# A change to a kernel

A Trainium2 kernel in raw Bass. Each change is traced through the code before it is run; then its result is given, and at the end why.

## The inputs

From the reference program:

~~~python
D_MODEL = 1024
BATCH = 1
SEQ = 1024
DEPTH = 2
DEC_BATCH = 8
DEC_SEQ = 8
PAST_LEN = 1024
PAGE_SIZE = 128
HEAD_DIM = 64
NSA_HEADS = 8
NSA_KV_HEADS = 2
NSA_GROUP = NSA_HEADS // NSA_KV_HEADS
NSA_WIDTH = NSA_HEADS * HEAD_DIM
KV_WIDTH = NSA_KV_HEADS * HEAD_DIM
NSA_COLS = NSA_WIDTH + 6 * KV_WIDTH + 3 * NSA_HEADS
RWKV_HEADS = 8
RWKV_WIDTH = RWKV_HEADS * HEAD_DIM
MIX_WIDTH = NSA_WIDTH + RWKV_WIDTH
DECAY_LORA = 64
ICLR_LORA = 64
GATE_LORA = 128
RW_COLS = 3 * RWKV_WIDTH + DECAY_LORA + ICLR_LORA + GATE_LORA
RW_SPLITS = (RWKV_WIDTH, RWKV_WIDTH + DECAY_LORA, 2 * RWKV_WIDTH + DECAY_LORA,
             3 * RWKV_WIDTH + DECAY_LORA, 3 * RWKV_WIDTH + DECAY_LORA + ICLR_LORA)
IN_COLS = NSA_COLS + RW_COLS
CMP_BLOCK = 32
CMP_STRIDE = 16
CMP_HIDDEN = 256
SEL_BLOCK = 64
SEL_TOPK = 8
N_LOCAL_BLOCKS = 2
WINDOW = 256
QUERY_BLOCK = 128
D_FF = 2752
CONV_WIDTH = 3
ROPE_THETA = 10000.0
NORM_EPS = 1e-6
GN_EPS = 64e-5
NEG_BIG = -1e30
~~~

The reference program's inputs, by name, type and shape:

~~~text
x_prompt: float32 [1, 1024, 1024]
x_sample: float32 [8, 8, 1024]
cache_kv: float32 [2, 80, 128, 4, 2, 64]
page_table: int32 [8, 8]
state_win: float32 [2, 8, 256, 2, 2, 64]
state_wkv: float32 [2, 8, 8, 64, 64]
state_shift: float32 [2, 8, 1792]
state_conv: float32 [2, 8, 2, 2752]
norm_mix: float32 [2, 1024]
w_in: float32 [2, 1024, 3096]
cmp_pe: float32 [2, 2, 32, 64]
cmp_w1: float32 [2, 2, 2048, 256]
cmp_w2: float32 [2, 2, 256, 64]
rw_mu: float32 [2, 1792]
rw_w0: float32 [2, 512]
rw_w_b: float32 [2, 64, 512]
rw_a0: float32 [2, 512]
rw_a_b: float32 [2, 64, 512]
rw_g_b: float32 [2, 128, 512]
rw_k_k: float32 [2, 512]
rw_k_a: float32 [2, 512]
rw_r_k: float32 [2, 8, 64]
rw_gn_w: float32 [2, 512]
rw_gn_b: float32 [2, 512]
w_out: float32 [2, 1024, 1024]
norm_ffn: float32 [2, 1024]
ffn_w_gate: float32 [2, 1024, 2752]
ffn_w_up: float32 [2, 1024, 2752]
ffn_conv_w: float32 [2, 3, 2752]
ffn_conv_b: float32 [2, 2752]
ffn_w_down: float32 [2, 2752, 1024]
norm_final: float32 [1024]
~~~

## The kernel

This version passes the check below. Parts that the changes do not touch are left out, as marked.

~~~python
from contextlib import ExitStack, contextmanager
import itertools
import math
import numpy as np
import concourse.bass as bass
from concourse import mybir
F32 = mybir.dt.float32
F32R = mybir.dt.float32r
I32 = mybir.dt.int32
ALU = mybir.AluOpType
ACT = mybir.ActivationFunctionType
AX = mybir.AxisListType
P = 128
# ... lines 14 to 16 left out
SEQ = 1024
NB = 8
# ... lines 19 to 25 left out
R4 = 4
# ... lines 27 to 32 left out
NCH = SEQ // CH
# ... lines 34 to 36 left out
BANK = 512
# ... lines 38 to 117 left out
def clear(sp, sems):
    nums = sorted(s.num for s in sems)
    first = nums[0]
    for n, after in zip(nums, nums[1:] + [None]):
        if after != n + 1:
            sp.sem_clear(range(first, n + 1))
            first = after
# ... lines 125 to 132 left out
_NUMBER = itertools.count()
class Scope(ExitStack):
# ... lines 135 to 137 left out
    def sb(self, name, shape, dt=F32, side=None):
        return self.enter_context(self.nc.sbuf_tensor(f"{name}_{next(_NUMBER)}", shape, dt, side=side))
    def place(self, base, tiles):
        out = []
        for name, shape in tiles:
            out.append(self.nc.alloc_sbuf_tensor_at(f"{name}_{next(_NUMBER)}", shape, F32, offset=base))
            base += math.prod(shape[1:]) * 4
        return out
# ... lines 146 to 155 left out
def f32(ap):
    return ap.bitcast(F32)
# ... lines 158 to 173 left out
def projections(nc, ps, cst, cbuf, ptab, carried, l, first, first_in, qT, ksT, kwT, vs, vw, gate, wend, kcz, vcz, A, O, X):
# ... lines 175 to 180 left out
    with Scope(nc) as sc, stage(nc, names) as (
# ... lines 182 to 189 left out
        def rounded_at(name, shape, at):
            return nc.alloc_sbuf_tensor_at(f"{name}_{next(_NUMBER)}", shape, F32R, offset=at)
# ... lines 192 to 208 left out
        before, edge = TT * 32, 2 * NB * (NQ + 1)
# ... lines 210 to 233 left out
        SPANS = (0, 384, NT - 384)
# ... lines 235 to 237 left out
        def raw_piece(j):
            i, k, kt = pieces[j]
# ... lines 240 to 249 left out
        def load_piece(sp, j):
            i, k, kt = pieces[j]
# ... lines 252 to 311 left out
        def _(sp):
# ... lines 313 to 368 left out
        def _(pool):
            def split_piece(j):
                i, k0, kt = pieces[j]
# ... lines 372 to 439 left out
        def features_tensor(pe):
            for n, (hp, grp) in enumerate(UNITS):
# ... lines 442 to 458 left out
                at, c0 = 32 * grp, o - SPANS[grp]
# ... lines 460 to 464 left out
        def _(pe):
# ... lines 466 to 578 left out
        def _(act):
# ... lines 580 to 620 left out
        def nsa_vector(dve):
            minus_sin = turns_of[:, 0:before].rearrange("p (t c) -> p t c", c=32)
            dve.tensor_scalar(minus_sin, cs[:, :, 32:64], -1.0, None, ALU.mult).then_inc(ta_done, 1)
            for s in range(NSA_STEPS):
                if s < len(NSA_GROUPS) * TT:
# ... lines 626 to 631 left out
                    first, second = (tb[0:m, 2 * i:2 * i + 2, 0:heads * 32].rearrange("p e (h d) -> p e h d", h=heads) for i in range(2))
# ... lines 633 to 701 left out
        def _(dve):
# ... lines 703 to 728 left out
            dve.tensor_copy(pick[:, 6:8], cst["blk"][:, 63:65]).then_inc(picked, 1)
            for at in SPAN_ROWS:
                rows, own, next8 = slice(at, at + 16), slice(at, at + 8), slice(at + 8, at + 16)
                dve.tensor_reduce(lower[at:at + 32, :], cst["ident"][at:at + 32, next8], AX.X, ALU.add)
                m = dve.scalar_tensor_tensor(out=heads_at[rows, :], in0=cst["ident"][rows, own], scalar=-1.0, in1=cst["ident"][rows, next8], op0=ALU.mult, op1=ALU.subtract)
# ... lines 734 to 740 left out
            for i, f in enumerate(F_ORDER):
# ... lines 742 to 744 left out
                if i - 2 in K_TILES:
                    dve.wait_ge(sq_ready, K_TILES.index(i - 2) + 1)
# ... lines 747 to 751 left out
                dve.tensor_tensor(rq, rq, rs[:, SEQ:NT].rearrange("p (b q) -> p b q", b=NB), ALU.mult).then_inc(scaled, 1)
# ... lines 753 to 757 left out
                dve.tensor_tensor(xs, rsm[:, u, :, 0:NQ], rq, ALU.subtract).then_inc(mixed0, 1)
# ... lines 759 to 767 left out
                if i == nf - 2:
# ... lines 769 to 773 left out
                    dve.scalar_tensor_tensor(out=kr_two[0:96, :], in0=f32(kr_hi[0:96, :]), scalar=lower[0:96, :], in1=kr[0:96, :], op0=ALU.mult, op1=ALU.subtract).then_inc(recip_ready, 1)
                if 3 <= i < 7:
                    if i == 3:
                        dve.wait_ge(picked, 3)
                    for at in SPAN_ROWS:
                        hp = i - 3
                        m = dve.tensor_copy(wide[hp][at:at + 16, :].rearrange("p (h c) -> p h c", c=HD), bc(heads_at[at:at + 16, 2 * hp:2 * hp + 2], HD))
                    m.then_inc(picked, 1)
            alternate(nsa_vector(dve), features_vector(dve))
PAIRS = NCH // 2
SCAN_STEPS = 19 * PAIRS
# ... lines 785 to 790 stand in the diff
        if i <= LEAD:
            next(chunk)
        next(scan)
        while done * (SCAN_STEPS - LEAD) < SAMPLE_STEPS * (i - LEAD):
# ... lines 795 to 801 stand in the diff
    cache, kvrows, winr, state_win, os_d, const_d = A["cache"], O["kvrows"], X["winr"], A["state_win"], X["os"], A["const"]
# ... lines 803 to 809 stand in the diff
    chunk_names = ("e_state_in e_gmask_in e_masks_in e_gram e_masked e_rows e_rows_copied e_x_made e_x_added e_ct_ready e_y_done e_y_copied e_z_done e_x_done "
                   "e_am_ready e_rm_ready e_p1_done e_p1_copied e_u_done e_u_copied e_uvm_ready e_st_done e_out_done e_out_copied e_gv_done "
                   "e_gv_copied e_s_added e_s_ready e_at_ready e_kept e_through")
    LEVELS = 3
    with Scope(nc) as sc, stage(nc, f"{scan_names} {sample_names} {chunk_names}") as (block, *sems):
# ... lines 815 to 817 left out
         e_gv_copied, e_s_added, e_s_ready, e_at_ready, e_kept, e_through) = sems[len(sems) - len(chunk_names.split()):]
# ... lines 819 to 825 stand in the diff
        rows_in, ct_ready, x1_made, x1_added = (rows_in0, rows_in1), (ct0, ct1), (x1m0, x1m1), (x1a0, x1a1)
        y_done, y_copied, z_done, x_done = (yd0, yd1), (yc0, yc1), (zd0, zd1), (xd0, xd1)
# ... lines 828 to 835 stand in the diff
            ("sc_yo", [P, 4, 64]), ("sc_AM", [P, 2, 4, NB, CH]), ("sc_S8", [P, 4, NB, 64]), ("sc_masks", [P, sum(w for _, w in parts)])))
        earbk, evT = first
        eUVm = eAM[:, :, :, :, :].rearrange("p a h n t -> p (a h n t)").rearrange("p (n e h d) -> p n e h d", n=NB, e=2, h=4)
        eoff, o = {}, 0
        for name, w in parts:
# ... lines 841 to 847 stand in the diff
        vT = sc.sb("rc_vT", [P, 2, 2, 4, CH])
# ... lines 849 to 858 left out
        S = sc.sb("rc_S", [P, 2, 4, 64])
# ... lines 860 to 865 left out
        bias = sc.sb("sa_bias", [P, 4])
        hid = sc.sb("sa_hid", [P, 2, 2, 2, 64])
# ... lines 868 to 875 left out
        wsum = pT[:, 0:8, :].rearrange("p n t -> p (n t)")
# ... lines 877 to 881 left out
        top = sc.sb("sa_top", [64, 8])
# ... lines 883 to 891 left out
        BA, BB, BC, BD = (b * BANK for b in range(4, 8))
        def load_pair(sp, p):
            u = p % 2
            for s in range(2):
                c = 2 * p + s
                sp.dma_start(arbk[:, u, s], arbk_d[c].rearrange("p h (a t) -> p h a t", a=4)).then_inc(rows_in[u], 16)
                sp.dma_start(vT[:, u, s], xmT[8:12, :, c * CH:(c + 1) * CH].rearrange("h p t -> p h t")).then_inc(rows_in[u], 16)
        def load_rows(sp, b):
            u = b % 2
            if b == NB:
                for n in range(4):
                    sp.dma_start(kvp2[:, u, n, :], kvrows[l, n * 256:(n + 1) * 256, :].rearrange("(p e) n -> p (e n)", e=2)).then_inc(row_in[u], 16)
                return
            for p in range(PAGES):
                page = sp.value_load(ptab[0:1, b * PAGES + p:b * PAGES + p + 1], min_val=0, max_val=NPHYS - 1)
                sp.dma_start(kvp2[64 * (p % 2):64 * (p % 2) + 64, u, p // 2, :], cache[l, page]).then_inc(row_in[u], 16)
            sp.dma_start(wk2[:, u], state_win[l, b].rearrange("(h p) n -> p h n", p=P)).then_inc(row_in[u], 16)
            sp.dma_start(kn2[:, u, :], kvrows[l, SEQ + b * NQ:SEQ + (b + 1) * NQ, 256:512]).then_inc(row_in[u], 16)
            sp.dma_start(wn2[:, u, :], winr[SEQ + b * NQ:SEQ + (b + 1) * NQ, :]).then_inc(row_in[u], 16)
# ... lines 911 to 1291 left out
        def scan_vector(dve):
            for p in range(PAIRS):
# ... lines 1294 to 1323 left out
                for s in range(2):
# ... lines 1325 to 1335 left out
                    dve.tensor_tensor(S[:, 1 - s], S[:, 1 - s], wend[:, :, 2 * p + s:2 * p + s + 1].to_broadcast([P, 4, 64]), ALU.mult).then_inc(s_ready, 1)
# ... lines 1337 to 1341 left out
        def sample_sync(sp):
# ... lines 1343 to 1345 left out
            for c in range(NB + 1):
# ... lines 1347 to 1351 left out
                for n in range(7 if c == NB else 9):
# ... lines 1353 to 1360 stand in the diff
                    return
                for n in range(6):
                    yield
# ... lines 1364 to 1369 stand in the diff
                yield
            for c in range(NB + 1):
                u = c % 2
# ... lines 1373 to 1410 stand in the diff
                        pe.wait_ge(hid_ready, 4 * c + e + 1)
                        for n in range(4):
                            o = (4 + e) * BANK + n * P
                            m = pe.transpose(ps[:, o:o + P], kvp[:, n, e * 512 + 256:e * 512 + 384], cst["ident"])
                        m.then_inc(sel_turned, 1)
                    pe.wait_ge(hid_ready, 4 * c + 3)
                    for n in range(2):
                        pe.transpose(ps[:, BC + n * P:BC + (n + 1) * P], wk[:, n, 0:P], cst["ident"])
                    pe.transpose(ps[:, BC + 256:BC + 264], wn[:, 0:P], cst["ident"][0:8, 0:8])
                    pe.transpose(ps[:, BC + 264:BC + 272], kn[:, 0:P], cst["ident"][0:8, 0:8]).then_inc(win_turned, 1)
                pe.wait_ge(hid_ready, 4 * c + 4)
# ... lines 1422 to 1428 left out
                m.then_inc(c_made, 1)
# ... lines 1430 to 1434 left out
                if c == 0:
                    pe.wait_ge(q_sorted, 1)
# ... lines 1437 to 1449 left out
                m.then_inc(s_scored, 1)
                yield
                pe.wait_ge(imp_ready, c + 1)
                pe.matmul(ps[0:64, BD + 384:BD + 401], K["same"], im[:, :], start=True, stop=True).then_inc(imp_done, 1)
# ... lines 1454 to 1457 left out
                pe.transpose(ps[0:8, BC + 128:BC + 192], sw[:, 256:264], cst["ident"][0:64, 0:64]).then_inc(p_turned, 1)
# ... lines 1459 to 1475 left out
                for n in range(8):
                    pe.transpose(ps[:, BA + n * 64:BA + n * 64 + 64], s_[:, n * P:(n + 1) * P], cst["ident"][0:64, 0:64])
                pe.transpose(ps[0:8, BB:BB + 64], s_[:, 1024:1032], cst["ident"][0:64, 0:64]).then_inc(s_turned, 1)
                yield
                pe.wait_ge(s_copied, c + 1)
                oo = [ps[32 * g:32 * g + 32, BD:BD + 64] for g in range(2)]
# ... lines 1482 to 1486 left out
                    m = pe.matmul(oo[g], pT[0:8, 8, 32 * g:32 * g + 32], kn[:, P + g * HD:P + (g + 1) * HD], start=False, stop=True)
# ... lines 1488 to 1494 stand in the diff
                    act.wait_ge(k_turned, 2 * c + i + 1)
                    if c:
# ... lines 1497 to 1517 stand in the diff
                if c:
                    act.wait_ge(s_scored, c)
                for e in range(2):
                    act.wait_ge(sel_turned, 2 * c + e + 1)
                    m = act.copy(ksT[:, e, :], ps[:, (4 + e) * BANK:(5 + e) * BANK])
                m.then_inc(ks_kept, 1)
                act.wait_ge(win_turned, c + 1)
                act.copy(wT[:, :], ps[:, BC:BC + 272]).then_inc(kw_kept, 1)
# ... lines 1526 to 1529 left out
                act.activation(pg[:, 1:64], ps[0:64, BD + 256:BD + 319], ACT.Exp, bias=st[:, 1:2], scale=SCALE, accum_out=st[:, 2:3]).then_inc(c_exp, 1)
                act.wait_ge(w_masked, c + 1)
                act.activation(sw[:, :], sw[:, :], ACT.Exp, bias=st[:, 5:6], scale=-1.0, accum_out=st[:, 6:7]).then_inc(w_exp, 1)
# ... lines 1533 to 1538 left out
                act.copy(pwT[0:8, 2, :], ps[0:8, BC + 128:BC + 192]).then_inc(p_copied, 1)
# ... lines 1540 to 1543 left out
                act.activation(s_[:, :], s_[:, :], ACT.Exp, bias=st[:, 12:13], scale=-1.0, accum_out=st[:, 13:14]).then_inc(s_exp, 1)
# ... lines 1545 to 1548 left out
                act.copy(pT[:, 0:8, :], ps[:, BA:BA + 512].rearrange("p (n t) -> p n t", n=8))
                act.copy(pT[0:8, 8, :], ps[0:8, BB:BB + 64]).then_inc(s_copied, 1)
                yield
# ... lines 1552 to 1563 stand in the diff
            dve.memset(pg[:, :], 0.0)
            dve.memset(kcz[:, :], 0.0)
            dve.memset(vcz[:, :], 0.0)
            dve.memset(hid[:, :, :, :, :], 0.0).then_inc(prepared, 1)
# ... lines 1568 to 1570 left out
            dve.wait_ge(cm_in, 16 * len(names))
            dve.wait_ge(gates_in, 128)
# ... lines 1573 to 1576 left out
            for c in range(NB + 1):
                o = o2[:, c % 2]
                for i in range(2):
                    kg = 2 * i + 1
                    dve.wait_ge(k_turned, 2 * c + i + 1)
                    if c:
# ... lines 1583 to 1589 stand in the diff
                for n in range(6):
                    if c == 0 and n == 1:
                        dve.wait_ge(bias_done, 1)
                        dve.tensor_copy(bias[:, :], ps[:, BD:BD + 4]).then_inc(bias_kept, 1)
                    yield
                dve.wait_ge(c_made, c + 1)
                if c == NB:
                    for g in range(2):
                        hf = slice(64 * g, 64 * g + 64)
                        dve.tensor_copy(kcz[hf, hf], ps[hf, BD:BD + 64])
                        dve.tensor_copy(vcz[hf, hf], ps[hf, BD + 64:BD + 128]).then_inc(kc_kept, 1)
# ... lines 1601 to 1603 left out
                dve.tensor_copy(vc[:, :, :], ps[0:64, BD + 64:BD + 192].rearrange("p (g d) -> p g d", g=2)).then_inc(kc_kept, 1)
# ... lines 1605 to 1624 left out
                dve.tensor_tensor(im2[:, 0, :], ps[0:64, BD + 384:BD + 401], K["skeep"], ALU.mult).then_inc(imp_read, 1)
# ... lines 1626 to 1632 left out
                dve.wait_ge(s_scored, c + 1)
# ... lines 1634 to 1655 left out
                step(dve.tensor_scalar(o, ps[0:64, BD + 448:BD + 512], gsel[:, c, 0:1], None, ALU.mult))
                step(dve.scalar_tensor_tensor(out=o, in0=ps[0:64, BC + 256:BC + 320], scalar=st[:, 7:8], in1=o, op0=ALU.mult, op1=ALU.add))
# ... lines 1658 to 1686 stand in the diff
            o = 0
            for name, w in parts:
# ... lines 1689 to 1705 left out
            sp.dma_start(X["gs"], gate[0:NS, 24 * (TT - 1):24 * TT]).then_inc(gs_kept, 16)
            for n in range(2):
# ... lines 1708 to 1713 stand in the diff
            sp.wait_ge(gs_kept, 16)
            for gr in range(8):
                sp.dma_start(gates[gr * 8:gr * 8 + 8, :, :], X["gs"].rearrange("(b q) n -> q b n", b=NB)).then_inc(gates_in, 16)
            sp.dma_start(O["win_p"][l], winr[SEQ - 256:SEQ, :]).then_inc(copied_out, 16)
            sp.dma_start(O["win_s"][l, :, 0:256 - NQ, :], state_win[l, :, NQ:256, :]).then_inc(copied_out, 16)
            sp.dma_start(O["win_s"][l, :, 256 - NQ:256, :], winr[SEQ:NT, :].rearrange("(b q) n -> b q n", b=NB)).then_inc(copied_out, 16)
            turns(scan_sync(sp), sample_sync(sp), chunk_sync(sp))
            sp.wait_ge(s_ready, NCH)
            sp.dma_start(O["wkv"][l, :, :, 0], S[:, 0]).then_inc(scan_kept, 16)
# ... lines 1723 to 1727 left out
        def _(pe):
            turns(scan_tensor(pe), sample_tensor(pe), chunk_tensor(pe))
        @block.scalar
        def _(act):
            turns(scan_scalar(act), sample_scalar(act), chunk_scalar(act))
        @block.vector
        def _(dve):
            turns(scan_vector(dve), sample_vector(dve), chunk_vector(dve))
        @block.gpsimd
        def _(pool):
            turns(scan_pool(pool), sample_pool(pool), chunk_pool(pool))
FPART = 8
class WeightRing:
    RAW = 3
    def __init__(self, nc, sc):
# ... lines 1743 to 1745 left out
        self.w_in = [sc.enter_context(nc.semaphore(f"wr_in{i}")) for i in range(self.RAW)]
        self.nc, self.base = nc, nc.sbuf_top
    def borrow(self, tiles):
        out, o = [], self.base
        for name, shape in tiles:
# ... lines 1751 to 1766 left out
def parts_of(job):
    kind, n, f0, kt = job
# ... lines 1769 to 1771 left out
def load_weights(sp, ring, l, j, A):
    kind, n, f0, kt = dense_products()[j]
    if kind == "both":
        for c, w in ((0, A["w_gate"]), (HD, A["w_up"])):
            sp.dma_start(ring.raw[:, j % ring.RAW, :, c:c + HD], w[l, n, :, :, 0:HD]).then_inc(ring.w_in[j % ring.RAW], 16)
# ... lines 1777 to 1783 left out
    elif f0 + kt == FF:
        for half in range(2):
            sp.dma_start(ring.raw[HD * half:HD * half + HD, j % ring.RAW, kt - 1, :], A["w_down"][l, n, 0:HD, FF - 1, :]).then_inc(ring.w_in[j % ring.RAW], 16)
        sp.dma_start(ring.raw[:, j % ring.RAW, 0:kt - 1, :], A["w_down"][l, n, :, f0:FF - 1, :]).then_inc(ring.w_in[j % ring.RAW], 16)
# ... lines 1788 to 1790 left out
    sp.dma_start(ring.raw[:, j % ring.RAW, 0:kt, :], w).then_inc(ring.w_in[j % ring.RAW], 16)
# ... lines 1792 to 1795 left out
def key_chunks():
    items, jobs = [], 0
    for t in T_ORDER:
        for br in (1, 0):
            first = max(0, t - 2) if br else 0
# ... lines 1801 to 1810 left out
def blend(attention, compressed, output, first=False):
    done_c = done_o = 0
    for i in range(ATTENTION_STEPS):
        if first:
            next(attention)
            assert not 1 <= i <= len(ITEMS) or done_c >= 7 * (T_ORDER.index(ITEMS[i - 1][0]) + 1) or ITEMS[i - 1][2]
        for _ in range(2 if i < 6 else 1):
            if done_c < COMPRESSED_STEPS:
                next(compressed)
                done_c += 1
        while done_o * (ATTENTION_STEPS - 6 - OUTPUT_FROM) < OUTPUT_STEPS * min(i + 1 - OUTPUT_FROM, ATTENTION_STEPS - 6 - OUTPUT_FROM):
            next(output)
            done_o += 1
        if not first:
            next(attention)
# ... lines 1826 to 1832 stand in the diff
    output_names = ("y_in0 y_in1 y_in2 y_in3 y_in4 y_in5 y_in6 y_in7 y_in8 v_in0 v_in1 loaded sig mean_ready centred squared summed_y var_ready rooted rstd_ready "
                    "bonus_done bonus_kept scaled_y weighted out_v g_done o_ready o_turned o_kept os_in os_turned os_kept chain_o chain_p")
    with Scope(nc) as sc, stage(nc, f"{attention_names} {compressed_names} {output_names}") as (block, *sems):
        na, ncm = len(attention_names.split()), len(compressed_names.split())
        (scored, masked, maxed, exped, scaled, normed, turned, copied, valued, summed, chain_a) = sems[:na]
        (padded, c_scored, c_max, c_sub, c_exp, p_ready, gated, c_turned, ptc_kept, topped, chain_c, sel_ready, causal_ready) = sems[na:na + ncm]
        y_in = sems[na + ncm:na + ncm + TT]
# ... lines 1840 to 1846 stand in the diff
        cg = sc.sb("cm_sg", [P, BANK])
        ptc = sc.sb("cm_pT", [P, 8, BANK])
        top = sc.sb("cm_top", [P, 2, 8])
# ... lines 1850 to 1853 left out
        sc.sb("cm_apart", [P, (home + EARLY_AT - nc.sbuf_base) // 32 * 8])
        assert nc.sbuf_base == home + EARLY_AT
        sc.sb("early", [P, 8192])
# ... lines 1857 to 1882 left out
        def attention_sync(sp):
            for _ in range(ATTENTION_STEPS):
                yield
        def attention_tensor(pe):
            def scores(i):
# ... lines 1888 to 1893 stand in the diff
                for g in range(2):
                    b, hf = score_bank(i, g), slice(64 * g, 64 * g + 64)
                    m = pe.matmul(ps[:, b:b + w], qT[hf, r, t * P:(t + 1) * P], kT[hf, a * P:a * P + w], start=True, stop=not diagonal)
# ... lines 1897 to 1937 left out
        def attention_scalar(act):
# ... lines 1939 to 1950 left out
            for i in range(-LAG, NI + 2):
                if 0 <= i - 2:
                    t, r, br, a, n, job, c, last = ITEMS[i - 2]
                    if br == 0 and r == R4 - 1 and last:
                        act.wait_ge(valued, i - 1)
                        act.copy(mixT[:, 0:4, t * P:(t + 1) * P], ps[:, OUTB:OUTB + BANK].rearrange("p (r t) -> p r t", r=R4)).then_inc(summed, 1)
# ... lines 1957 to 2056 left out
                    dve.tensor_copy(identr[:, :], cst["ident"]).then_inc(causal_ready, 1)
# ... lines 2058 to 2263 left out
        def _(sp):
# ... lines 2265 to 2282 left out
        def _(pe):
            blend(attention_tensor(pe), compressed_tensor(pe), output_tensor(pe), first=True)
        @block.scalar
        def _(act):
            blend(attention_scalar(act), compressed_scalar(act), output_scalar(act), first=True)
        @block.vector
        def _(dve):
            blend(attention_vector(dve), compressed_vector(dve), output_vector(dve), first=True)
        @block.gpsimd
        def _(pool):
            blend(attention_pool(pool), compressed_pool(pool), output_pool(pool), first=True)
def dense_layer(nc, ps, cst, l, ring, mixT, mixl, home, carried, A, O, X):
# ... lines 2295 to 2301 left out
    with Scope(nc) as sc, stage(
# ... lines 2303 to 2315 left out
        before = sc.sb("de_before", [P, FF, NB, 2])
# ... lines 2317 to 2327 left out
        def _(sp):
            def load_x(r):
                kind, n, f0, kt = jobs[residual[r]]
                source = A["xT"] if kind == "out" and l == 0 else xres
                sp.dma_start(xr[:, r % 2, :], source[n]).then_inc(x_in[r % 2], 16)
            def keep_x(r):
                kind, n, f0, kt = jobs[residual[r]]
# ... lines 2335 to 2351 left out
            for j in range(len(jobs)):
# ... lines 2353 to 2357 left out
                kind, n, f0, kt = jobs[j]
# ... lines 2359 to 2371 left out
        def _(pool):
# ... lines 2373 to 2383 left out
        def _(pe):
# ... lines 2385 to 2430 left out
        def _(act):
# ... lines 2432 to 2485 left out
        def _(dve):
# ... lines 2487 to 2515 left out
            for j, (kind, n, f0, kt) in enumerate(jobs):
# ... lines 2517 to 2561 left out
                if kind in ("gate", "both"):
# ... lines 2563 to 2568 left out
                    dve.tensor_tensor(gs[pr, :, 2:NQ + 2], ps[pr, b + 2 * BANK + 256:b + 2 * BANK + 320].rearrange("p (b q) -> p b q", b=NB),
                                      rs[pr, SEQ:NT].rearrange("p (b q) -> p b q", b=NB), ALU.mult).then_inc(gate_scaled, 1)
# ... lines 2571 to 2588 left out
                    dve.tensor_tensor(c[pr, :], c[pr, :], rs[pr, :], ALU.mult).then_inc(weighed, 1)
                    dve.wait_ge(weighed, q + 1)
                if kind in ("up", "both"):
# ... lines 2592 to 2600 left out
                    dve.tensor_tensor(low, h[pr, :], f32(hh[pr, n - f0, :]), ALU.subtract).then_inc(h_split, 1)
# ... lines 2602 to 2604 left out
EARLY_AT = 13600 * 4
def ahead_of_mixing(nc, home):
    out, base = [], home + EARLY_AT
    for name, shape in (("cm_const", [P, MIX_WIDTH]), ("ro_rk", [P, 4, NT]), ("ro_ga", [P, NT]), ("ro_rk8", [P, 4, 8])):
        out.append(nc.alloc_sbuf_tensor_at(name, shape, F32, offset=base))
# ... lines 2610 to 2616 left out
def load_ahead(sp, early, rows_early_in, l, A, X):
    km, rk, ga, rk8 = early
    sp.dma_start(rk[:, :, :], X["rk"].rearrange("h p t -> p h t")).then_inc(rows_early_in, 16)
    sp.dma_start(rk8[:, :, :], A["rk8"][l]).then_inc(rows_early_in, 16)
    sp.dma_start(ga[:, :], X["xmT"][13]).then_inc(rows_early_in, 16)
def between_layers(nc, home):
    size = KD * NT * 4
    xh, xl = (nc.alloc_sbuf_tensor_at(n, [P, KD, NT], F32R, offset=home + i * size) for i, n in enumerate(("xh", "xl")))
    return xh, xl, nc.alloc_sbuf_tensor_at("rs", [P, NT], F32, offset=home + 2 * size)
def trunk(nc, A, O, X):
    with ExitStack() as top:
        pst = top.enter_context(nc.psum_tensor("ps", [P, 8 * BANK], F32))
        ps = pst[:, :]
# ... lines 2630 to 2639 stand in the diff
                wend = mixed.sb("wend", [P, 4, NCH + NB])
                kcz = mixed.sb("kcz", [P, P])
                vcz = mixed.sb("vcz", [P, P])
                if l == 0:
                    home = nc.sbuf_base
                    carried = between_layers(nc, home)
# ... lines 2646 to 2656 stand in the diff
GPERM = np.arange(24).reshape(2, 4, 3).transpose(2, 1, 0).reshape(-1)
RPERM = np.concatenate([np.arange(0, 512), np.arange(576, 1088), np.arange(1088, 1600),
                        np.arange(512, 576), np.arange(1600, 1664), np.arange(1664, 1792)])
SPERM = np.arange(512).reshape(4, 2, 64).transpose(1, 0, 2).reshape(-1)
def tiles(v, n):
    return np.ascontiguousarray(v.reshape(v.shape[0], n, P).transpose(0, 2, 1))
def layout(i):
    c = np.ascontiguousarray
    a = {"const": constants(), "rope": rope_tables()}
    x = np.concatenate([i["x_prompt"].reshape(SEQ, D), i["x_sample"].reshape(NS, D)])
# ... lines 2667 to 2708 left out
OUTS = {"yT": (KD, P, NT), "kvrows": (L, NTP, 512), "win_p": (L, 256, 256), "win_s": (L, NB, 256, 256),
# ... lines 2710 to 2712 left out
def build(nc, arrays):
    A = {n: nc.dram_tensor(f"in_{n}", a.shape, mybir.dt.from_np(a.dtype), kind="ExternalInput").ap() for n, a in arrays.items()}
    O = {n: nc.dram_tensor(f"out_{n}", s, F32, kind="ExternalOutput").ap() for n, s in OUTS.items()}
    X = {n: nc.dram_tensor(f"scr_{n}", s, F32, kind="Internal").ap() for n, s in SCRATCH.items()}
    trunk(nc, A, O, X)
def unlay(o):
    y = o["yT"].reshape(D, NT).T
    kv = o["kvrows"]
# ... lines 2721 to 2737 left out
~~~

## The check

Each version is built for the chip and then run in the instruction-level simulator with its race detector on. The run must end, and the outputs must be finite and agree with the reference within bounds. A version can fail by a data race, a semaphore race, a deadlock, NaN or inf, wrong values, a read of memory that it has not written, or a refusal by the build. The simulator fills memory that was never written with NaN and refuses most reads of bytes that still belong to an earlier tile. The race detector takes semaphore waits and drains, with what follows from them, as order. Queue order serves between TensorE's matmuls and transposes, except in the row-tile case below; on another engine it does not order a compute instruction's write after an earlier compute instruction's read, whatever the distance. It also counts as data races, when nothing orders them, two engines on one PSUM bank and 32-partition quadrant, reads included; two matmuls from different row tiles of one tiling mode into one bank and quadrant; and two Pool instructions in which different Q7 cores both read or both write the same 16 partitions, the cores being counted from each operand's start partition. A wait on an engine's compute instruction covers its earlier compute instructions. Most reads of SBUF or PSUM bytes last written under another tensor's name are refused, padding included.

## Change 1, to the kernel above

~~~diff
--- before.py
+++ after.py
@@ -785,6 +785,9 @@
 SAMPLE_STEPS = 4 + 16 * NB + 9
 LEAD = 10
 ROWS_IN = 16 * (PAGES + 3)
+BLOCK = 20
+BLOCK_PRODUCTS = [(kv, i, q) for kv in range(2) for i in range(3) for q in range(16)]
+WEIGH_ORDER = [(kv, q) for q in range(10) for kv in range(2)] + [(kv, q) for kv in range(2) for q in range(10, 16)]
 def turns(scan, sample, chunk):
     done = 0
     for i in range(1, SCAN_STEPS + 1):
@@ -795,7 +798,7 @@
             next(sample)
             done += 1
     assert next(scan, "end") == "end" and next(sample, "end") == "end" and next(chunk, "end") == "end"
-def scan_with_samples(nc, ps, cst, l, first, first_in, early, early_in, rows_early_in, scan_kept, wend, kcz, vcz, qT, gate, ptab, A, O, X):
+def scan_with_samples(nc, ps, cst, l, first, first_in, early, early_in, rows_early_in, kept_in, scan_kept, wend, kcz, vcz, qT, ksT_all, kwT_all, vs, vw, high_at, gate, ptab, A, O, X):
     HALF = (slice(0, 64), slice(64, 128))
     OTHER = (slice(64, 128), slice(0, 64))
     arbk_d, xmT, yr_d, vr_d = X["arbk"], X["xmT"], X["yr"], X["vr"]
@@ -803,7 +806,7 @@
     scan_names = ("rows_in0 rows_in1 masks_in zeroed gram turned masked at_ready ct_ready0 ct_ready1 x1_made0 x1_made1 x1_added0 x1_added1 rows_copied "
                   "gv_done gv_copied y_done0 y_done1 y_copied0 y_copied1 z_done0 z_done1 x_done0 x_done1 p1_done p1_copied u_done "
                   "u_top u_bottom st_done s_added s_ready out_done out_copied rows_kept y_kept")
-    sample_names = ("row_in0 row_in1 sorted q_sorted cm_in gates_in prepared weighed bias_done bias_kept k_turned k_even k_odd hidden hid_ready sel_turned "
+    sample_names = ("row_in0 row_in1 sorted spilled w_high w_low raw_done raw_kept q_sorted cm_in gates_in prepared weighed bias_done bias_kept k_turned k_even odd_high k_odd hidden hid_ready sel_turned "
                     "win_turned c_made kc_kept ks_kept kw_kept c_scored w_scored s_scored c_maxed c_exp c_ready imp_ready w_masked "
                     "w_exp imp_done imp_read p_turned p_copied c_out w_out s_masked s_exp s_turned s_copied s_out "
                     "out_ready o_kept chain_s w1_in gs_kept copied_out")
@@ -819,7 +822,7 @@
         (rows_in0, rows_in1, masks_in, zeroed, gram, turned, masked, at_ready, ct0, ct1, x1m0, x1m1, x1a0, x1a1, rows_copied,
          gv_done, gv_copied, yd0, yd1, yc0, yc1, zd0, zd1, xd0, xd1, p1_done, p1_copied, u_done,
          u_top, u_bottom, st_done, s_added, s_ready, out_done, out_copied, rows_kept, y_kept) = scan_sems
-        (row_in0, row_in1, sorted_, q_sorted, cm_in, gates_in, prepared, weighed, bias_done, bias_kept, k_turned, k_even, k_odd, hidden, hid_ready, sel_turned,
+        (row_in0, row_in1, sorted_, spilled, w_high, w_low, raw_done, raw_kept, q_sorted, cm_in, gates_in, prepared, weighed, bias_done, bias_kept, k_turned, k_even, odd_high, k_odd, hidden, hid_ready, sel_turned,
          win_turned, c_made, kc_kept, ks_kept, kw_kept, c_scored, w_scored, s_scored, c_maxed, c_exp, c_ready, imp_ready, w_masked,
          w_exp, imp_done, imp_read, p_turned, p_copied, c_out, w_out, s_masked, s_exp, s_turned, s_copied, s_out,
          out_ready, o_kept, chain_sem, w1_in, gs_kept, copied_out) = sample_sems
@@ -828,8 +831,12 @@
         row_in = (row_in0, row_in1)
         parts = (("gmask_s", P), ("seqt", NB * CH), ("seqp", NB))
         base = nc.sbuf_base
-        region = sc.sb("sc_region", [P, 13600])
-        kvp2, kvc, kt, ksT, wT = sc.place(base, (("sa_kvp", [P, 2, 4, 1024]), ("sa_kvc", [P, 4, 4, P]), ("sa_kt", [P, 4, 8, 64]), ("sa_ksT", [P, 2, 512]), ("sa_wT", [P, 272])))
+        region = sc.sb("sc_region", [P, 14336])
+        kvp2, _, ksT, kvc = sc.place(base, (("sa_kvp", [P, 2, 4, 1024]), ("sa_kt_at", [P, 2, 4, 8, 64]), ("sa_ksT", [P, 2, 512]), ("sa_kvc", [P, 4, 2, P])))
+        wT, = sc.place(high_at[0] + 16384, (("sa_wT", [P, 272]),))
+        def rounded_at(name, shape, at):
+            return nc.alloc_sbuf_tensor_at(f"{name}_{next(_NUMBER)}", shape, F32R, offset=at)
+        kth, ktl = (rounded_at(name, [P, 2, 8, 2, 64], base + 4 * (8192 + 2048 * i)) for i, name in enumerate(("sa_kth", "sa_ktl")))
         (_, _, eG, eAT, eCT, eXX, eys, ep1, ebkr, eUV, eGV, eyo, eAM, eS8, emasks) = sc.place(base, (
             ("sc_arbk_at", [P, 4, 4, CH]), ("sc_vT_at", [P, 4, CH]), ("sc_G", [P, 2, 4, P]), ("sc_AT", [P, 4, CH]), ("sc_CT", [P, LEVELS, 4, CH]),
             ("sc_XX", [P, 2, 4, CH]), ("sc_ys", [P, 4, CH]), ("sc_p1", [P, 4, 64]), ("sc_bkr", [P, 4, P]), ("sc_UV", [P, 2, 4, 64]), ("sc_GV", [P, 2, 4, 64]),
@@ -841,7 +848,10 @@
             eoff[name] = emasks[:, o:o + w]
             o += w
         egmask, seqt, seqp = (eoff[name] for name, _ in parts)
+        w1_at = nc.sbuf_base
         w1 = sc.sb("cp_w1", [P, 2, 16, 256])
+        w1h = [rounded_at("cp_w1h", [P, 16, 256], at) for at in high_at]
+        w1l = [rounded_at("cp_w1l", [P, 16, 256], w1_at + kv * 16 * 256 * 4) for kv in range(2)]
         w2 = sc.sb("cp_w2", [P, 2, 2, HD])
         pe_ = sc.sb("cp_pe", [P, 2, 16])
         arbk = sc.sb("rc_arbk", [P, 2, 2, 4, 4, CH])
@@ -1353,8 +1363,14 @@
                     yield
                 if c == NB:
                     sp.wait_ge(hidden, 4 * (NB + 1))
+                    sp.wait_ge(spilled, 48)
                     a = CO[MIX_CONSTANTS[0]][0]
+                    sp.dma_start(kwT_all[:, 0:SEQ], xmT[5, :, 0:SEQ]).then_inc(early_in, 16)
+                    sp.dma_start(qT[:, :, 0:SEQ], xmT[0:4, :, 0:SEQ].rearrange("h p t -> p h t")).then_inc(early_in, 16)
                     sp.dma_start(early[0][:, :], const_d[:, a:a + MIX_WIDTH]).then_inc(early_in, 16)
+                    sp.dma_start(ksT_all[:, 0:SEQ], xmT[4, :, 0:SEQ]).then_inc(kept_in, 16)
+                    sp.dma_start(vw[:, 0:SEQ].rearrange("p (t c) -> p t c", c=P), winr[0:SEQ, P:2 * P].rearrange("(t p) c -> p t c", p=P)).then_inc(kept_in, 16)
+                    sp.dma_start(vs[:, 0:SEQ].rearrange("p (t c) -> p t c", c=P), kvrows[l, 0:SEQ, 256 + P:512].rearrange("(t p) c -> p t c", p=P)).then_inc(kept_in, 16)
                     load_ahead(sp, early, rows_early_in, l, A, X)
                     yield
                     yield
@@ -1364,6 +1380,11 @@
                 sp.wait_ge(out_ready, c + 1)
                 sp.dma_start(os_d[c], o2[:, c % 2]).then_inc(o_kept, 16)
                 yield
+        def turn_hidden(pe, c, kv):
+            pe.wait_ge(raw_kept, 2 * c + kv + 1)
+            for half in range(2):
+                o = (5 + 2 * kv) * BANK + half * P
+                pe.transpose(ps[:, o:o + 127], ksT[0:127, 0, 256 * kv + half * P:256 * kv + (half + 1) * P], cst["ident"][0:127, 0:127]).then_inc(hidden, 1)
         def sample_tensor(pe):
             pe.wait_ge(e_s_added, 4)
             for n in range(4):
@@ -1373,38 +1394,41 @@
                 kvp, wk, kn, wn = kvp2[:, u], wk2[:, u], kn2[:, u], wn2[:, u]
                 for i in range(2):
                     if i == 0:
-                        pe.wait_ge(sorted_, c + 1)
                         if c:
                             pe.wait_ge(s_copied, c)
                     elif c:
                         pe.wait_ge(out_ready, c)
                     else:
                         pe.wait_ge(w1_in, 96)
+                    pe.wait_ge(sorted_, 2 * c + i + 1)
                     for kg in (2 * i, 2 * i + 1):
                         for n in range(4):
                             o = (4 + kg) * BANK + n * P
-                            m = pe.transpose(ps[:, o:o + P], kvc[:, n, kg, :], cst["ident"])
+                            m = pe.transpose(ps[:, o:o + P], kvc[:, n, kg % 2, :], cst["ident"])
                     m.then_inc(k_turned, 1)
                     yield
-                for kv in range(2):
-                    for half in range(2):
-                        b = (4 + 2 * kv + half) * BANK
-                        for part in range(2):
-                            if half == 0 and part == 0:
-                                pe.wait_ge(k_even, 2 * c + kv + 1)
-                                pe.wait_ge(k_odd, 2 * c + kv + 1)
-                            for q in range(8 * part, 8 * part + 8):
-                                m = pe.matmul(ps[:, b:b + 126], w1[:, kv, q, half * P:(half + 1) * P],
-                                              kt[:, 2 * kv:2 * kv + 2, q % 8, q // 8:q // 8 + 63], start=(q == 0), stop=(q == 15))
-                            if part:
-                                m.then_inc(hidden, 1)
-                            if c == 0 and kv == 0 and half == 0 and part == 0:
-                                pe.wait_ge(weighed, 32)
-                                for n in range(4):
-                                    m = pe.matmul(ps[:, BD + n:BD + n + 1], wsum[:, n * P:(n + 1) * P], cst["ones"][:, 0:1], start=True, stop=True)
-                                m.then_inc(bias_done, 1)
-                            if (half, part) != (0, 1):
-                                yield
+                for n in range(0, 96, BLOCK):
+                    for kv, i, q in BLOCK_PRODUCTS[n:n + BLOCK]:
+                        if i == 0 and q == 0:
+                            pe.wait_ge(k_even, 2 * c + kv + 1)
+                            pe.wait_ge(k_odd, 2 * c + kv + 1)
+                        if c == 0 and i != 1 and q % 4 == 0:
+                            pe.wait_ge(w_low if i else w_high, 4 * kv + q // 4 + 1)
+                        x, w = ((kth, w1h[kv]), (ktl, w1h[kv]), (kth, w1l[kv]))[i]
+                        m = pe.matmul(ps[0:127, (4 + 2 * kv) * BANK:(4 + 2 * kv) * BANK + 256], x[:, kv, q % 8, :, :].rearrange("p g c -> p (g c)")[:, q // 8:q // 8 + 127],
+                                      w[:, q, :], start=(i == 0 and q == 0), stop=(i == 2 and q == 15))
+                        if i == 2 and q == 15:
+                            m.then_inc(raw_done, 1)
+                    if c == 0 and n == 0:
+                        pe.wait_ge(weighed, 32)
+                        for k in range(4):
+                            m = pe.matmul(ps[:, BD + k:BD + k + 1], wsum[:, k * P:(k + 1) * P], cst["ones"][:, 0:1], start=True, stop=True)
+                        m.then_inc(bias_done, 1)
+                    if n == 3 * BLOCK:
+                        turn_hidden(pe, c, 0)
+                    yield
+                turn_hidden(pe, c, 1)
+                yield
                 if c < NB:
                     pe.wait_ge(row_in[u], ROWS_IN * (c // 2 + 1))
                     for e in range(2):
@@ -1488,7 +1512,13 @@
                 m.then_inc(s_out, 1)
                 yield
         def sample_scalar(act):
+            act.wait_ge(w1_in, 96)
+            act.wait_ge(spilled, 48)
+            act.wait_ge(q_sorted, 1)
             for n in range(4):
+                for j in (2 * n, 2 * n + 1):
+                    kv, q = j // 4, j % 4 * 4
+                    act.copy(w1h[kv][:, q:q + 4, :], w1[:, kv, q:q + 4, :]).then_inc(w_high, 1)
                 yield
             for c in range(NB + 1):
                 for i in range(2):
@@ -1497,21 +1527,28 @@
                         act.wait_ge(hidden, 4 * c)
                     else:
                         act.wait_ge(e_through, 1)
-                    act.copy(kt[:, 2 * i], ps[:, (4 + 2 * i) * BANK:(5 + 2 * i) * BANK].rearrange("p (c f) -> p f c", f=8)).then_inc(k_even, 1)
-                    yield
-                if c == 0:
-                    act.wait_ge(prepared, 1)
-                    act.wait_ge(bias_kept, 1)
-                for n in range(4):
-                    if n % 2 == 0:
+                    act.copy(kth[:, i, :, 0], ps[:, (4 + 2 * i) * BANK:(5 + 2 * i) * BANK].rearrange("p (c f) -> p f c", f=8)).then_inc(k_even, 1)
+                    yield
+                for n in range(3):
+                    yield
+                for kv in range(2):
+                    act.wait_ge(raw_done, 2 * c + kv + 1)
+                    if c and kv == 0:
+                        act.wait_ge(s_scored, c)
+                    act.copy(ksT[0:127, 0, 256 * kv:256 * kv + 256], ps[0:127, (4 + 2 * kv) * BANK:(4 + 2 * kv) * BANK + 256]).then_inc(raw_kept, 1)
+                    yield
+                    if c == 0 and kv == 0:
+                        act.wait_ge(prepared, 1)
+                        act.wait_ge(bias_kept, 1)
+                    for half in range(2):
+                        n, o = 2 * kv + half, (5 + 2 * kv) * BANK + half * P
+                        act.wait_ge(hidden, 4 * c + n + 1)
+                        if c:
+                            act.wait_ge(c_made, c)
+                        act.activation(hid[:, kv, half, :, 0:63], ps[:, o:o + P].rearrange("p (g c) -> p g c", g=2)[:, :, 0:63],
+                                       ACT.Silu, bias=bias[:, n:n + 1]).then_inc(hid_ready, 1)
+                    if kv == 0:
                         yield
-                    b = (4 + n) * BANK
-                    act.wait_ge(hidden, 4 * c + n + 1)
-                    if c:
-                        act.wait_ge(c_made, c)
-                    act.activation(hid[:, n // 2, n % 2, :, 0:63], ps[:, b:b + 126].rearrange("p (g c) -> p g c", g=2),
-                                   ACT.Silu, bias=bias[:, n:n + 1]).then_inc(hid_ready, 1)
-                    yield
                 if c == NB:
                     yield
                     return
@@ -1552,12 +1589,12 @@
                 yield
         def weigh(dve, first, last):
             for n in range(first, last):
-                q, kv = n // 2, n % 2
+                kv, q = WEIGH_ORDER[n]
                 acc, row = wsum[:, 256 * kv:256 * kv + 256], w1[:, kv, q, :]
                 if q == 0:
                     dve.tensor_scalar(acc, row, pe_[:, kv, q:q + 1], None, ALU.mult).then_inc(weighed, 1)
                 else:
-                    dve.wait_ge(weighed, n - 1)
+                    dve.wait_ge(weighed, WEIGH_ORDER.index((kv, q - 1)) + 1)
                     dve.scalar_tensor_tensor(out=acc, in0=row, scalar=pe_[:, kv, q:q + 1], in1=acc, op0=ALU.mult, op1=ALU.add).then_inc(weighed, 1)
         def sample_vector(dve):
             step = Chain(dve, chain_sem)
@@ -1583,7 +1620,11 @@
                         dve.wait_ge(hidden, 4 * c)
                     else:
                         dve.wait_ge(e_through, 1)
-                    dve.tensor_copy(kt[:, kg], ps[:, (4 + kg) * BANK:(5 + kg) * BANK].rearrange("p (c f) -> p f c", f=8)).then_inc(k_odd, 1)
+                    dve.tensor_copy(kth[:, i, :, 1], ps[:, (4 + kg) * BANK:(5 + kg) * BANK].rearrange("p (c f) -> p f c", f=8)).then_inc(odd_high, 1)
+                    dve.wait_ge(odd_high, 2 * c + i + 1)
+                    dve.tensor_tensor(ktl[:, i, :, 1], ps[:, (4 + kg) * BANK:(5 + kg) * BANK].rearrange("p (c f) -> p f c", f=8), f32(kth[:, i, :, 1]), ALU.subtract)
+                    dve.wait_ge(k_even, 2 * c + i + 1)
+                    dve.tensor_tensor(ktl[:, i, :, 0], ps[:, (3 + kg) * BANK:(4 + kg) * BANK].rearrange("p (c f) -> p f c", f=8), f32(kth[:, i, :, 0]), ALU.subtract).then_inc(k_odd, 1)
                     if c == 0:
                         weigh(dve, 26 + 3 * i, 29 + 3 * i)
                     yield
@@ -1658,29 +1699,41 @@
                 dve.scalar_tensor_tensor(out=o, in0=ps[0:64, BD:BD + 64], scalar=st[:, 14:15], in1=o, op0=ALU.mult, op1=ALU.add).then_inc(out_ready, 1)
                 yield
         def sample_pool(pool):
-            def sort_rows(c):
-                pool.wait_ge(row_in[c % 2], ROWS_IN * (c // 2 + 1) if c < NB else ROWS_IN * (NB // 2) + 64)
-                if c:
-                    pool.wait_ge(k_turned, 2 * c)
+            def low_weights(j):
+                kv, q = j // 4, j % 4 * 4
+                pool.wait_ge(w_high, j + 1)
+                pool.wait_ge(weighed, WEIGH_ORDER.index((kv, q + 3)) + 1)
+                pool.tensor_tensor(w1l[kv][:, q:q + 4, :], w1[:, kv, q:q + 4, :], f32(w1h[kv][:, q:q + 4, :]), ALU.subtract).then_inc(w_low, 1)
+            def sort_rows(c, kv):
+                if kv == 0:
+                    pool.wait_ge(row_in[c % 2], ROWS_IN * (c // 2 + 1) if c < NB else ROWS_IN * (NB // 2) + 64)
+                if c + kv:
+                    pool.wait_ge(k_turned, 2 * c + kv)
                 else:
                     pool.wait_ge(e_st_done, 4)
                 for n in range(4):
-                    m = pool.tensor_copy(kvc[:, n].rearrange("p kg (e d) -> p e kg d", e=2),
-                                         kvp2[:, c % 2, n].rearrange("p (e a kg d) -> p e a kg d", e=2, a=2, kg=4)[:, :, 0])
+                    m = pool.tensor_copy(kvc[:, n].rearrange("p g (e d) -> p e g d", e=2),
+                                         kvp2[:, c % 2, n].rearrange("p (e a v g d) -> p e a v g d", e=2, a=2, v=2, g=2)[:, :, 0, kv])
                 m.then_inc(sorted_, 1)
             pool.tensor_copy(qs[:, :, :].rearrange("p b (r t) -> p b r t", r=R4),
                              qT[:, :, SEQ:NT].rearrange("p r (b t) -> p b r t", b=NB)).then_inc(q_sorted, 1)
             for n in range(4):
-                yield
-            sort_rows(0)
+                if n < 3:
+                    low_weights(2 * n)
+                    low_weights(2 * n + 1)
+                yield
+            sort_rows(0, 0)
             for c in range(NB + 1):
+                sort_rows(c, 1)
                 for n in range(9):
+                    if c == 0 and n in (2, 3):
+                        low_weights(4 + n)
                     yield
                 if c == NB:
                     return
                 for n in range(7):
                     if n == 0:
-                        sort_rows(c + 1)
+                        sort_rows(c + 1, 0)
                     yield
         @block.sync
         def _(sp):
@@ -1708,6 +1761,9 @@
                 sp.dma_start(w1[:, n], A["w1"][l, n]).then_inc(w1_in, 16)
                 sp.dma_start(w2[:, n], A["w2"][l, n]).then_inc(w1_in, 16)
                 sp.dma_start(pe_[:, n], A["pe"][l, n]).then_inc(w1_in, 16)
+            sp.dma_start(xmT[0:4, :, 0:SEQ].rearrange("h p t -> p h t"), qT[:, :, 0:SEQ]).then_inc(spilled, 16)
+            sp.dma_start(xmT[4, :, 0:SEQ], ksT_all[:, 0:SEQ]).then_inc(spilled, 16)
+            sp.dma_start(xmT[5, :, 0:SEQ], kwT_all[:, 0:SEQ]).then_inc(spilled, 16)
             for n in names:
                 a, w = CO[n]
                 sp.dma_start(cm[:, off[n]:off[n] + w], const_d[0:64, a:a + w]).then_inc(cm_in, 16)
@@ -1826,7 +1882,7 @@
         if 0 <= i < len(ITEMS):
             assert done_c >= 7 * (T_ORDER.index(ITEMS[i][0]) + 1) or ITEMS[i][2]
     assert next(attention, "end") == "end" and next(compressed, "end") == "end" and next(output, "end") == "end"
-def prompt_mixing(nc, ps, cst, l, early, early_in, rows_early_in, scan_kept, home, ring, mixT, kcz, vcz, qT, ksT, kwT, vs, vw, gate, A, X):
+def prompt_mixing(nc, ps, cst, l, early, early_in, rows_early_in, kept_in, scan_kept, home, ring, mixT, kcz, vcz, qT, ksT, kwT, vs, vw, gate, A, X):
     NI = len(ITEMS)
     attention_names = "scored masked maxed exped scaled normed turned copied valued summed chain_a"
     compressed_names = "padded c_scored c_max c_sub c_exp p_ready gated c_turned ptc_kept topped chain_c sel_ready causal_ready"
@@ -1840,7 +1896,7 @@
         (v_in0, v_in1, loaded, sig, mean_ready, centred, squared, summed_y, var_ready, rooted, rstd_ready,
          bonus_done, bonus_kept, scaled_y, weighted, out_v, g_done, o_ready, o_turned, o_kept, os_in, os_turned, os_kept, chain_o, chain_p) = sems[na + ncm + TT:]
         v_in = (v_in0, v_in1)
-        early_count, rows_count = 16 * (l + 1), 48 * (l + 1)
+        early_count, rows_count = 48 * (l + 1), 48 * (l + 1)
         s = sc.sb("at_s", [P, LAG, 2, BANK])
         pT = sc.sb("at_pT", [P, 2, 2, 4 * P])
         cs = sc.sb("cm_s", [P, BANK])
@@ -1888,6 +1944,10 @@
                 t, r, br, a, n, job, c, last = ITEMS[i]
                 w = n * P
                 kT = kwT if br else ksT
+                if i == 0:
+                    pe.wait_ge(early_in, early_count)
+                if i == R4:
+                    pe.wait_ge(kept_in, 48 * (l + 1))
                 if 2 * i - 1 > 0:
                     pe.wait_ge(masked, 2 * i - 1)
                 diagonal = br == 0 and a + n == t + 1
@@ -2630,10 +2690,12 @@
         cbuf = top.enter_context(nc.sbuf_tensor("cbuf", [P, 3 * P], F32))
         ptab = top.enter_context(nc.sbuf_tensor("ptab", [1, NB * PAGES], I32))
         cst = {n: cbuf[:, i * P:(i + 1) * P] for i, n in enumerate(("ident", "ones", "blk"))}
-        early_in, rows_early_in, scan_kept, first_in = (top.enter_context(nc.semaphore(n)) for n in ("early_in", "rows_early_in", "scan_kept", "first_in"))
+        early_in, rows_early_in, kept_in, scan_kept, first_in = (top.enter_context(nc.semaphore(n)) for n in ("early_in", "rows_early_in", "kept_in", "scan_kept", "first_in"))
         for l in range(L):
             with Scope(nc) as mixed:
+                high_at = [nc.sbuf_base]
                 qT = mixed.sb("qT", [P, R4, NT])
+                high_at.insert(0, nc.sbuf_base)
                 ksT, kwT = (mixed.sb(n, [P, NT]) for n in ("ksT", "kwT"))
                 vs, vw = (mixed.sb(n, [P, NTP]) for n in ("vs", "vw"))
                 gate = mixed.sb("gate", [P, TT * 24])
@@ -2646,11 +2708,11 @@
                     early = ahead_of_mixing(nc, home)
                     first = ahead_of_scan(nc, home)
                 projections(nc, ps, cst, cbuf, ptab, carried, l, first, first_in, qT, ksT, kwT, vs, vw, gate, wend, kcz, vcz, A, O, X)
-                scan_with_samples(nc, ps, cst, l, first, first_in, early, early_in, rows_early_in, scan_kept, wend, kcz, vcz, qT, gate, ptab, A, O, X)
+                scan_with_samples(nc, ps, cst, l, first, first_in, early, early_in, rows_early_in, kept_in, scan_kept, wend, kcz, vcz, qT, ksT, kwT, vs, vw, high_at, gate, ptab, A, O, X)
                 tail = Scope(nc)
                 mixT, mixl = tail.shared((("mixT", [P, KD, NT], F32), ("de_mixl", [P, KD, NT], F32R)))
                 ring = WeightRing(nc, tail)
-                prompt_mixing(nc, ps, cst, l, early, early_in, rows_early_in, scan_kept, home, ring, mixT, kcz, vcz, qT, ksT, kwT, vs, vw, gate, A, X)
+                prompt_mixing(nc, ps, cst, l, early, early_in, rows_early_in, kept_in, scan_kept, home, ring, mixT, kcz, vcz, qT, ksT, kwT, vs, vw, gate, A, X)
             with tail:
                 dense_layer(nc, ps, cst, l, ring, mixT, mixl, home, carried, A, O, X)
 QPERM = np.arange(512).reshape(2, 4, 64).transpose(1, 0, 2).reshape(-1)
~~~

### Trace

1. The hunks in order.
- Constants: `BLOCK = 20`, 96 `BLOCK_PRODUCTS`, `WEIGH_ORDER`.
- Signature and semaphores: new `spilled w_high w_low raw_done raw_kept odd_high`, and `kept_in`.
- Layout: `region` 13600→14336 floats; `kvc` halves; F32R `kth`, `ktl` at floats 8192 and 10240; `wT` at `high_at[0] + 16384`.
- F32R `w1h` over `ksT`... and `qT`; `w1l` over `w1`.
- `sample_sync`: reloads `kwT_all`, `qT` (`early_in`) and `ksT_all`, `vw`, `vs` (`kept_in`).
- `turn_hidden` and `sample_tensor`: three products per kv into banks 4 and 6, transposes into banks 5 and 7.
- `sample_scalar`: `w1h` copies, `kth` copy, raw copy into `ksT`, Silu from banks 5 and 7.
- `weigh`: new order. `sample_vector`: `kth`/`ktl` split.
- `sample_pool`: `low_weights`, `sort_rows(c, kv)`.
- Sync prologue: three spills to `xmT[0:6]`.
- `prompt_mixing`: `early_count` 48, two waits. `trunk`: `high_at`.

2. Overlay bytes. `RPERM` ends at 1792 = 14 tiles and `xmT[13]` is read; `NT` = 1024 + 64 = 1088 by `rs[:, SEQ:NT]` with 8×8 samples. `high_at = [ksT base, qT base]`. `w1h[1]` (16384 B) covers `qT` bytes 0..16384 of 17408: rows 0 to 2 whole, row 3 up to column 832. `w1h[0]` covers `ksT` (4352 B), `kwT`, `vs`, and part of `vw`. With `NTP` = 1152 (not printed; nine tiles of 128) `vs` ends at 13312 and `vw` at 17920; `wT` takes 16384..17472, inside `vw`'s floats 768..1040. The reloads restore columns 0:SEQ only. The printed reads `qT[hf, r, t*P:(t+1)*P]` and `kT[hf, a*P:a*P+w]` are prompt columns; other readers in `prompt_mixing` are left out.

3. Writes of `w1h` against readers of the old tenants. ACT waits `spilled` 48 (three spills, 16 each, full count) and `q_sorted` 1 (Pool's `qs` copy of `qT[:, :, SEQ:NT]`). Both readers are ordered before the first `act.copy(w1h...)`. The spill overwrites `xmT[0:6]`; `load_pair` reads `xmT[8:12]`, `load_ahead` reads `xmT[13]`. Other readers of `xmT[0:6]` are left out.

4. `w1l` overwrites `w1` in place under another name. Who reads `w1[:, kv, q:q+4]`? ACT's copy j (`w_high` j+1, waited), and `weigh` up to `(kv, q+3)` (waited). Indices: kv 0, q<10 → 2q; kv 1 → 2q+1; kv 0, q 10..15 → 20..25; kv 1 → 26..31. j=0 waits 7, j=2 waits (0,11) → 22, j=3 waits 26, j=4 waits 8, j=5 waits (1,7) → 16, j=6 waits (1,11) → 28, j=7 waits 32. `weighed` comes from DVE alone, so a wait covers earlier rows. The accumulation wait `index((kv, q-1)) + 1` orders `acc`. No printed read of `w1` follows.

5. Can Pool block on `weighed`? Prologue steps need up to 26; the calls for n<26 are left out, and `26 + 3 * i` implies they precede c=0. j=6 and 7 sit at c=0, n=2,3, after DVE's steps i=0,1 give 29 and 32. DVE there waits `k_turned`, fed by `sort_rows(0,0)` and `(0,1)`, both earlier in Pool's order. No cycle on printed lines.

6. Step counts. PE: 2 + 5 blocks (n=0,20,40,60,80) + 1 = 8; before: 2 + 2×3 = 8. ACT: 2 + 3 + (2+1) = 8; before: 2 + 6 = 8. Pool unchanged. `SAMPLE_STEPS` holds. Alignment: raw kv 0 finishes at product 47, in block 40 (step 4); ACT copies at step 5; PE's `turn_hidden(c,0)` ends step 5; ACT's Silu is in step 6. Product 95 falls in step 6; ACT copies in step 7, PE turns in step 7, ACT's Silu begins step 8. PE needs `w_low` 5,6 at products 80, 84 and 7,8 at 88, 92, step 6; Pool gives 7,8 at steps 2,3. Every wait points to the same or an earlier step.

7. `kvc` reuse. `sort_rows(c,kv)` waits `k_turned` 2c+kv: (0,1) waits 1, (1,0) waits 2, (8,1) waits 17, each the transposes that last read `kvc`. PE waits `sorted_` 2c+i+1: 1, 2, ..., 18. One increment per call, in that order. `kvc` now lies at floats 13312..14336, covering the tail of `eS8` (11008..13056 is before it) and `emasks` from 13056. The first write waits `e_st_done` 4. Before, `kvc` lay at 8192..10240 over `eyo`/`eAM`. Whether every read of `egmask`, `seqt`, `seqp` precedes `e_st_done` 4 depends on the chunk streams, which are left out.

8. PSUM banks at i=0. ACT reads bank 4 after `k_turned`; DVE reads bank 5, then `dve.wait_ge(k_even, 2*c+i+1)` precedes its read of bank `3 + kg` = 4. Two readers of bank 4 are ordered. `odd_high` orders the `kth` write before its read. PE's product into bank 4 waits `k_even` and `k_odd`, the latter on DVE's last read. Same for banks 6 and 7 at i=1. At c=0 the `bias` matmul writes bank 7 after product 19 having waited `k_odd` 1 and `weighed` 32; weigh 31 follows DVE's bank-7 reads in queue only. The wait on weigh 31 covers earlier DVE instructions, so it closes. `turn_hidden(0,1)` writes bank 7 after `raw_kept` 2, which ACT gives after `bias_kept` 1.

9. `kth`/`ktl` rewrite at c≥1: ACT and DVE wait `hidden` 4c, incremented by the transposes that follow all 96 products. The raw copy into `ksT[0:127, 0]` waits `s_scored` c; `act.copy(ksT[:, e, :])` follows `sel_turned`, a PE increment after `turn_hidden`. Closed. At c=8, `s_scored` 8 exists from c=7.

10. Written bytes. The matmul's stationary operand spans flat columns `q//8 .. q//8+127` of 128: all written, `kth[:, i, :, 0]` by ACT and `[..., 1]` by DVE. Output row m = g·64 + c. Silu reads columns 0..62 and 64..126 of each 128, inside the 127 written by the transpose. Row 63 mixes groups and Silu never reads it. Values: hi·hi + lo·hi + hi·lo drops only lo·lo.

11. Legality. The DVE subtracts take one PSUM input each. Pool's subtract is SBUF only, the same partitions on all operands. F32R destinations from DVE match a printed use (`kr_two`). An F32R matmul with 127 stationary columns: the Trainium skill, "PSUM — Partial Sum Buffer", states that float32r matmuls force the full column group and that written quadrants are cleared; it states no limit on an odd count. The PSUM write covers 256 floats, within one bank.

12. Reloads. `sp.wait_ge(hidden, 36)` covers PE's reads of `w1h`; `spilled` 48 orders the DRAM read. `vw[:, 0:SEQ]` overlaps `wT` floats 768..1024. `wT` is last written at c=7 and read by PE scores at c=7, before `hidden` 36; ACT's write is consumed by those scores. Closed. `early[0]` starts at float 13600 from `home`, possibly over the new `kvc`; its PE reads precede `hidden` 36. `early_in` totals 48 per layer and `kept_in` 48: waits are full counts. Items 0..3 are `br` 1 by `for br in (1, 0)`, using `kwT`; their use of `vw` before i=4 depends on the lag, left out.

13. Space grows 2944 B; the total cannot be formed.

14. Weighing. No printed line yields a fault on any schedule. The riskiest new access is Pool's in-place write of `w1l` over `w1`, closed by `pool.wait_ge(w_high, j + 1)` and the `weighed` wait. Open on unseen lines: `kvc` over `emasks`, `vw` read before `kept_in`, space, and the odd-width F32R matmul. The forecast is a pass.

Verdict before the run: it passes the check (chance of passing: 62 in 100).

### Result

The version failed with a data race.

~~~text
PsumBankConflict: PSUM bank conflict (core 0): Activation READ(ps) and the earlier PE WRITE(ps) both use PSUM bank 7, partitions 0-31, and nothing orders them: the earlier instruction is PE instruction #3810 and engine Activation is only synchronized with PE instructions through #3809.
Prior Instruction I-7706 :  PE Matmult out=[dt.float32@ps_set+3712:[[4096, 128], [1, 127]]] in=[dt.float32@cbuf_set:[[384, 127], [1, 127]], dt.float32@sa_ksT_36_4662_set+384:[[1024, 127], [1, 128]]] start_tensor_calc=True stop_tensor_calc=True is_transpose=True tile_size=(128, 128) tile_position=(0, 0)  update:S[hidden]++1
Current Instruction I-11157 : ACT Activation wait:S[c_made]>=2 out=[dt.float32@sa_hid_82_set+256:[[512, 128], [64, 2], [1, 63]]] in=[dt.float32@ps_set+3584:[[4096, 128], [64, 2], [1, 63]], dt.float32@sa_bias_81_set+2:[[4, 128], [1, 1]], 1, 0] func=ActivationFunctionType.Silu  update:S[hid_ready]++1
~~~

## Trying a fix

The message pairs PE's transpose into ps+3712, bank 7 plus 128 floats, with ACT's Silu from ps+3584, the start of bank 7; c_made>=2 makes c=2. Here kv=1: ACT reads half 0 and PE writes half 1. turn_hidden increments hidden once per half, so ACT's wait for 4c+n+1 = 11 ends at PE #3809, while #3810, which gives 12, writes the same bank and quadrants. Change 1 moved the two halves from separate banks into one, o = (5 + 2 * kv) * BANK + half * P, and kept the per-half wait. The first Silu has to wait for both transposes: 4c+2kv+2. Waiting there keeps PE's stream and the hidden totals unchanged. The same line mends kv=0 in bank 5. The raw banks 4 and 6 each have one completed product group before ACT reads.

~~~diff
--- before.py
+++ after.py
@@ -1543,5 +1543,5 @@
                     for half in range(2):
                         n, o = 2 * kv + half, (5 + 2 * kv) * BANK + half * P
-                        act.wait_ge(hidden, 4 * c + n + 1)
+                        act.wait_ge(hidden, 4 * c + 2 * kv + 2)
                         if c:
                             act.wait_ge(c_made, c)
~~~

Each Silu now follows both transposes into its bank: hidden must reach 4c+2 for bank 5 and 4c+4 for bank 7. Both transposes sit in one turn_hidden call that waits only on raw_kept, which ACT gives earlier, so no cycle arises. No count or space changes. Remaining risk lies in faults the run had not reached: the reloads, vw before kept_in, and the values. These rest partly on left-out lines and lower the chance. Chance of passing: 76 in 100.

The patched version passed the check.

The run confirms that the longer wait removes the conflict; the patched version was not run on a chip. The patch cures the fault: both transposes into the bank end before the first Silu reads it. It gives up the overlap of the half 0 Silu with the half 1 transpose. The same line serves kv 0 in bank 5, where no run showed a failure, so that part rests on the code.

## Why change 1 failed

The rule that decides the case is the check's: two engines on one bank and quadrant need order, even at disjoint columns. The Trainium skill, "PSUM — Partial Sum Buffer", agrees. The earlier kernel had this same wait, protected by `b = (4 + n) * BANK`, one bank per n. By that skill page a chip would be harmed when the accesses overlap: a collision error and wrong values read (not run).

The trace in hindsight. Step 8, headed "PSUM banks at i=0", checked `turn_hidden(0,1)` only against the earlier `bias` read and never paired the transposes with the Silu. Step 10 came closest: "Silu reads columns 0..62 and 64..126 of each 128, inside the 127 written by the transpose". It tested written bytes and did not ask what the unchanged `hidden` wait still ordered.

Step 7 gives both places of `kvc` rightly, but its offsets of `eS8` and `emasks` and its overlap with `eyo` are unsupported. With `CH` = 64 (inferred, not printed) `eS8` lies at 10240..12288 and `emasks` ends at 12936, so `kvc` at 13312 covers neither; the old `kvc` at 8192..10240 lay over `eAM` (6144..10240) but not over `eyo` (5888..6144). Step 14's "No printed line yields a fault on any schedule" is false: the printed `hidden` wait and the printed bank index make this one. The lines that the trace left open stand unchanged in the patched version, which passed.

To carry over. When a change moves PSUM outputs that had a bank each into column ranges of one bank, recount every reader's kept wait. Each of the other engine's writes to that bank and quadrant must be ordered before the read or after it, not only the write of the columns read.
